# A change to a kernel

A Trainium2 kernel in Tile. Each change is traced through the code before it is run; then its result is given, and at the end why.

## The inputs

From the reference program:

~~~python
D_MODEL = 2048
BATCH = 1
SEQ = 256
DEPTH = 2
CHUNK = 64
N_META = 16
D_FF = 4 * D_MODEL
MIX_WIDTH = D_MODEL
POOL_WIDTH = MIX_WIDTH // 2
POOL_WINDOWS = (2, 4, 8, 16)
POOL_GROUP = POOL_WIDTH // len(POOL_WINDOWS)
SSM_WIDTH = MIX_WIDTH - POOL_WIDTH
SSM_GROUP_CH = 16
SSM_GROUPS = SSM_WIDTH // SSM_GROUP_CH
SSM_STATE = 64
DT_MIN = 0.001
DT_MAX = 0.1
HEAD_DIM = 128
N_HEADS = D_MODEL // HEAD_DIM
N_KV_HEADS = 4
KV_GROUP = N_HEADS // N_KV_HEADS
IDX_HEADS = 16
IDX_DIM = 64
ROPE_THETA = 500000.0
ROPE_FRAC = 4
TOPK_MAX = 256
Q_BLOCK = 128
EPS = 1e-6
N_EVEN = (DEPTH + 1) // 2
N_ODD = DEPTH // 2
Q_W = N_HEADS * HEAD_DIM
KV_W = N_KV_HEADS * HEAD_DIM
IQ_W = IDX_HEADS * IDX_DIM
C_IN_WIDTH = Q_W + 2 * KV_W + IQ_W + IDX_DIM + IDX_HEADS
kernel_name = 'hybrid_pool_s5_dsa_block'
_drawn_inputs = setup_inputs
def setup_inputs(seed: int = 0) -> dict:
    key = jax.random.key(seed)
    ks = jax.random.split(key, 24)
    f32 = jnp.float32
    def nrm(k, shape, s):
        return jax.random.normal(k, shape, f32) * s
    n_idx = jnp.arange(SSM_STATE, dtype=f32)
    return {
        'x': nrm(ks[0], (BATCH, SEQ, D_MODEL), 1.0),
        'meta': nrm(ks[1], (N_META, D_MODEL), 1.0),
        'norm_g': 1.0 + nrm(ks[2], (DEPTH, 4, D_MODEL), 0.02),
        'ab_w_in': nrm(ks[3], (N_EVEN, D_MODEL, MIX_WIDTH), D_MODEL ** -0.5),
        'pool_w': nrm(ks[4], (N_EVEN, len(POOL_WINDOWS), POOL_GROUP, POOL_GROUP), POOL_GROUP ** -0.5),
        'pool_scale': 1.0 + nrm(ks[5], (N_EVEN, POOL_WIDTH), 0.02),
        's5_lambda_re': -0.5 + nrm(ks[6], (N_EVEN, SSM_GROUPS, SSM_STATE), 0.01),
        's5_lambda_im': math.pi * n_idx + nrm(ks[7], (N_EVEN, SSM_GROUPS, SSM_STATE), 0.01),
        's5_log_dt': jax.random.uniform(ks[8], (N_EVEN, SSM_GROUPS), f32, math.log(DT_MIN), math.log(DT_MAX)),
        's5_b_re': nrm(ks[9], (N_EVEN, SSM_GROUPS, SSM_STATE, SSM_GROUP_CH), (2.0 * SSM_GROUP_CH) ** -0.5),
        's5_b_im': nrm(ks[10], (N_EVEN, SSM_GROUPS, SSM_STATE, SSM_GROUP_CH), (2.0 * SSM_GROUP_CH) ** -0.5),
        's5_c_re': nrm(ks[11], (N_EVEN, SSM_GROUPS, SSM_GROUP_CH, SSM_STATE), (2.0 * SSM_STATE) ** -0.5),
        's5_c_im': nrm(ks[12], (N_EVEN, SSM_GROUPS, SSM_GROUP_CH, SSM_STATE), (2.0 * SSM_STATE) ** -0.5),
        's5_d': nrm(ks[13], (N_EVEN, SSM_GROUPS, SSM_GROUP_CH), 1.0),
        's5_w_glu': nrm(ks[14], (N_EVEN, SSM_WIDTH, SSM_WIDTH), SSM_WIDTH ** -0.5),
        'ab_w_out': nrm(ks[15], (N_EVEN, MIX_WIDTH, D_MODEL), MIX_WIDTH ** -0.5),
        'c_w_in': nrm(ks[16], (N_ODD, D_MODEL, C_IN_WIDTH), D_MODEL ** -0.5),
        'c_w_out': nrm(ks[17], (N_ODD, Q_W, D_MODEL), Q_W ** -0.5),
        'mlp_w1': nrm(ks[18], (DEPTH, D_MODEL, D_FF), D_MODEL ** -0.5),
        'mlp_w2': nrm(ks[19], (DEPTH, D_FF, D_MODEL), D_FF ** -0.5),
    }
def setup_inputs(seed=0):
    import zlib
    import numpy as np
    out = dict(_drawn_inputs(seed))
    spreads = {}
    factors = {}
    for name, (base, spread) in spreads.items():
        noise = np.random.default_rng([zlib.crc32(name.encode()), seed]).standard_normal(out[name].shape)
        drawn = base * np.exp(spread * noise) if base else spread * noise
        out[name] = __import__('jax').numpy.asarray(drawn.astype(out[name].dtype))
    for name, factor in factors.items():
        out[name] = (out[name] * factor).astype(out[name].dtype)
    return out
~~~

## The kernel

This version passes the check below. Parts that the changes do not touch are left out, as marked.

~~~python
import math
from contextlib import ExitStack
import numpy as np
import concourse.bass as bass
import concourse.tile as tile
from concourse import mybir
F32 = mybir.dt.float32
F32R = mybir.dt.float32r
I32 = mybir.dt.int32
AF = mybir.ActivationFunctionType
ALU = mybir.AluOpType
AX = mybir.AxisListType.X
MULT, ADD, SUB, MAX = ALU.mult, ALU.add, ALU.subtract, ALU.max
T = 272
D = 2048
META = 16
CHUNK = 64
EPS = 1e-6
NCH = 16
WINDOWS = (2, 4, 8, 16)
L = 8
NK = T // L
NUNIT = 8
TOPK = 64
NH = 16
HD = 128
NEG = -3.0e38
MASKED = 1.0e30
MAGIC = 12582912.0
N_HALF = 684
def f32split(x, bits):
# ... lines 32 to 39 stand in the diff
        self.marks = []
    def mark(self, label):
        self.marks.append((label, self.last.ins.name))
    def next(self, what, size=1024):
        nc, i = self.nc, len(self.plan)
        self.plan.append(what)
        if i % 2 == 0:
            self.tile = self.raw.tile([128, 2048], F32, name="wraw")
            if i >= 8:
                nc.sync.dma_start(out=self.tile, in_=self.wall[i // 2])
        half = slice((i % 2) * 1024, (i % 2) * 1024 + 1024)
# ... lines 51 to 58 stand in the diff
def build(ctx, nc, tc, A, out, dbg=None, stop=None):
    vec, act, pe, sp, pool = nc.vector, nc.scalar, nc.tensor, nc.sync, nc.gpsimd
    sq = nc.gpsimd
    dbg = dbg or (lambda name, ap: None)
    keep = ctx.enter_context(tc.tile_pool(name="keep", bufs=1))
# ... lines 64 to 76 stand in the diff
    def load_h(q):
        sp.dma_start(out=h[q // 2][:, (q % 2) * 4:(q % 2) * 4 + 4, :], in_=A["hT"][:, 4 * q:4 * q + 4, :])
    load_h(0)
# ... lines 80 to 93 stand in the diff
        vec.scalar_tensor_tensor(out=out, in0=in0, scalar=scalar, in1=in1, op0=op0, op1=op1)
    def tsc(out, in0, s1, s2, op0, op1=None):
        if op1 is None:
            vec.tensor_scalar(out=out, in0=in0, scalar1=s1, scalar2=None, op0=op0)
        else:
            vec.tensor_scalar(out=out, in0=in0, scalar1=s1, scalar2=s2, op0=op0, op1=op1)
    def copy(out, in_, scale=1.0):
        act.activation(out=out, in_=in_, func=AF.Copy, scale=scale)
    def split(hi, lo, src):
        copy(hi, src)
        tt(lo, src, hi.bitcast(F32), SUB)
    def three(o, wh, wl, ah, al, first, last):
# ... lines 106 to 162 stand in the diff
        return hi, lo
    def acts(hl, t0=0, n=None):
        hi, lo = hl
        n = n or T - t0
        return lambda c: (hi[c // 8][:, c % 8, t0:t0 + n], lo[c // 8][:, c % 8, t0:t0 + n])
    def normed_split(layer, i, c, hl, t0=0):
        hi, lo = hl[0][c // 8][:, c % 8, t0:], hl[1][c // 8][:, c % 8, t0:]
# ... lines 170 to 178 stand in the diff
            tt(hx(c, t0), hx(c, t0), t[:, :n], ADD)
# ... lines 180 to 226 stand in the diff
        kd = dram.tile([NUNIT, 128, 15 * 16], F32, name="kd")
        qd = dram.tile([NUNIT, 128, 1024], F32, name="qd")
        lam = mx.tile([128, 3, 32], F32, name="lam")
        U = mx.tile([128, 64, NK], F32, name="U")
        S = mx.tile([128, NK, 64], F32, name="S")
        un = resid.tile([128, 8, T], F32, name="acc")
# ... lines 233 to 239 stand in the diff
            if q == 0:
                sp.dma_start(out=ident, in_=A["ident"])
                sp.dma_start(out=lam, in_=A["lam"])
                box["ps"] = ps1()
            for c in range(4 * q, 4 * q + 4):
                normed_split(0, 0, c, a)
            for c in range(4 * q, 4 * q + 4):
                x = tmp.tile([128, T], F32, name="sq", tag="t1", bufs=4)
                act.activation(out=x, in_=hx(c), func=AF.Square)
                for i in range(4):
                    pe.matmul(out=box["ps"][:w, i:i + 1], lhsT=x[:, i * w:i * w + w], rhs=ones[:, 0:1],
                              start=c == 0 and i == 0, stop=c == NCH - 1, skip_group_check=True)
            if q == 3:
# ... lines 253 to 278 stand in the diff
        up = resid.tile([128, 8, T], F32, name="acc")
# ... lines 280 to 286 stand in the diff
        psc = mx.tile([128, 8], F32, name="psc")
        sq.dma_start(out=psc, in_=A["pscale"])
        yp = [apool.tile([128, 8, T], F32R, name="a") for _ in range(2)]
        wp = None
        for g, win in enumerate(WINDOWS):
            u = up[:, 2 * g:2 * g + 2, :]
            cur, sh = u, 1
            while sh < win:
                nxt = tmp.tile([128, 2, T], F32, name="win", tag="t2", bufs=4)
                copy(nxt[:, :, :sh], cur[:, :, :sh])
# ... lines 297 to 307 left out
            pt = pt2()
# ... lines 309 to 313 left out
            for m in range(2):
                c = 2 * g + m
                copy(yp[0][:, c, :], pt[:, m, :T], scale=psc[:, c:c + 1])
                stt(yp[1][:, c, :], pt[:, m, :T], psc[:, c:c + 1], yp[0][:, c, :].bitcast(F32), MULT, SUB)
        dbg("yp_hi", yp[0].bitcast(F32))
        st.mark("pool_w")
        g2 = resid.tile([128, 8, T], F32, name="h")
        gl = [apool.tile([128, 8, T], F32R, name="a") for _ in range(2)]
        outs = y_out(mx, pw, st_tile, U, S, YI, qd, gl, g2)
        for _ in tabs:
            pass
        mix = [resid.tile([128, 8, T], F32, name="acc") for _ in range(2)]
        yget = lambda c: (yp[0][:, c, :], yp[1][:, c, :])
# ... lines 327 to 333 stand in the diff
        dbg("g2", g2)
        ys = [apool.tile([128, 8, T], F32R, name="a") for _ in range(2)]
        gget = lambda c: (gl[0][:, c, :], gl[1][:, c, :])
# ... lines 337 to 363 stand in the diff
        def t(dt=F32, w=32):
            if (n[0] % 1024) + w > 1024:
                n[0] += 1024 - n[0] % 1024
            x = space[n[0] // 1024][:, n[0] % 1024:n[0] % 1024 + w]
            n[0] += w
            return x.bitcast(dt) if dt != F32 else x
        def accurate_exp(x):
            k, r, p, ki, e = t(), t(), t(), t(I32), t()
            tsc(k, x, 1.0 / math.log(2.0), MAGIC, MULT, ADD)
            tsc(k, k, MAGIC, None, SUB)
# ... lines 374 to 452 left out
        vec.reciprocal(out=den, in_=den)
# ... lines 454 to 467 left out
        pr, pi = (t(w=288).rearrange("p (a m) -> p a m", m=9) for _ in range(2))
# ... lines 469 to 473 left out
        for m in (1, 2, 4):
# ... lines 475 to 483 left out
            tt(pi[:, :, o], xr, bi, MULT)
            tt(w, xi, br, MULT)
            tt(pi[:, :, o], pi[:, :, o], w, ADD)
        ard = mx.tile([128, 32, 2, 9], F32, name="ard")
        aix = mx.tile([128, 32, 2, 9], F32, name="aix")
        for i in range(2):
            vec.tensor_copy(ard[:, :, i, :], pr)
        vec.tensor_copy(aix[:, :, 0, :], pi)
        tsc(aix[:, :, 1, :], pi, -1.0, None, MULT)
        return f1, f2, ard, aix
# ... lines 494 to 506 stand in the diff
            f2u = f2[:, 4 * i:4 * i + 4, :].rearrange("p a r -> p (a r)")[:, :, None].to_broadcast([128, 8, 16])
            x1 = mx.tile([128, 8, 16], F32, name="x1", bufs=2)
            x2 = mx.tile([128, 8, 16], F32, name="x2", bufs=2)
            tt(x1, b, f1u, MULT)
            tt(x2, bs, f2u, MULT)
            tt(x1, x1, x2, ADD)
            copy(x2.rearrange("p (a r) c -> p a r c", r=2), x1.rearrange("p (a r) c -> p a r c", r=2)[:, :, ::-1, :])
            ad = ard[:, 4 * i:4 * i + 4].rearrange("p a r m -> p (a r) m")
            ax = aix[:, 4 * i:4 * i + 4].rearrange("p a r m -> p (a r) m")
            qf, wf = st_tile("q"), st_tile("w")
            q, w = (x.rearrange("p (a j c) -> p a j c", a=8, j=8) for x in (qf, wf))
# ... lines 518 to 540 stand in the diff
            p4, w4 = (x.rearrange("p (a j c) -> p a j c", a=8, j=8) for x in (p, w))
            tt(p4, ad[:, :, 8:0:-1][:, :, :, None].to_broadcast(sh), x1[:, :, None, :].to_broadcast(sh), MULT)
# ... lines 543 to 552 stand in the diff
                    x = 2 * (g // 2) + ri
                    o = 64 * (g % 2)
                    pe.matmul(out=ps[o:o + 64, NK * x:NK * x + NK], lhsT=m1[:, 128 * x + o:128 * x + o + 64],
                              rhs=U[:, 8 * i + g, :], start=True, stop=True)
            copy(S[:, :, 8 * i:8 * i + 8].rearrange("p k x -> p x k"),
                 ps[:, :8 * NK].rearrange("p (x k) -> p x k", k=NK))
        def toeplitz(p):
            tz = mx.tile([128, 2, 8, 128], F32, name="tz")
            src = kd[2 * p:2 * p + 2].rearrange("u (g c) x -> c (u g) x", c=16)
# ... lines 562 to 565 left out
        def inside(p, tz):
            for u in range(2):
                i = 2 * p + u
                py = ps1()
# ... lines 570 to 585 left out
                yield
        inside(3, tz)
    def y_out(mx, pw, st_tile, U, S, YI, qd, gl, g2):
        a8, x8 = pw[2][:, :, :, 8], pw[3][:, :, :, 8]
        qs = {}
# ... lines 591 to 615 stand in the diff
                pe.transpose(pd[:, NK * j:NK * j + NK], yt[:, j].rearrange("p g c -> p (g c)"), ident[:NK, :NK])
            y = tmp.tile([128, T], F32, name="y", tag="t1", bufs=4)
            copy(y.rearrange("p (k j) -> p j k", j=L), pd[:, :T].rearrange("p (j k) -> p j k", j=L))
            w = tmp.tile([128, T], F32, name="w", tag="t1", bufs=4)
            act.activation(out=w, in_=y, func=AF.Square)
            tsc(w, w, 0.044715, 1.0, MULT, ADD)
            tt(w, w, y, MULT)
            act.activation(out=w, in_=w, func=AF.Tanh, scale=math.sqrt(2.0 / math.pi))
            stt(g2[:, i, :], w, 1.0, y, ADD, MULT)
            copy(gl[0][:, i, :], g2[:, i, :], scale=0.5)
            stt(gl[1][:, i, :], g2[:, i, :], 0.5, gl[0][:, i, :].bitcast(F32), MULT, SUB)
        for k in range(1, NK - 1):
            hp = S[:, k - 1, :].rearrange("p (a r) -> p a r", r=2)
            hk = S[:, k, :].rearrange("p (a r) -> p a r", r=2)
            w1 = mx.tile([128, 32, 2], F32, name="w1", bufs=2)
            w2 = mx.tile([128, 32, 2], F32, name="w2", bufs=2)
# ... lines 632 to 647 left out
            if i % 2:
                yield
        turn(NUNIT - 1)
    def mixer1(a, at):
        aget = acts(a)
# ... lines 653 to 665 stand in the diff
        KI = slot[:, 6 * T:7 * T]
        V = at.tile([128, 3, 512], F32, name="V")
        rk = at.tile([32, 4, T], F32, name="rk", tag="xs", bufs=2)
        sp.dma_start(out=rk, in_=A["rope_k"])
# ... lines 670 to 689 stand in the diff
        for x in range(2):
            hi, lo = st.next(("c_in", 1024 * x, 8, 4096, 80), 640)
            for i in range(8):
                ah, al = aget(8 * x + i)
                three(pt[:80, :T], hi[:, 80 * i:80 * i + 80], lo[:, 80 * i:80 * i + 80], ah, al,
                      x == 0 and i == 0, x == 1 and i == 7)
        tt(KI[0:64], pt[0:64, :T], rb[0:64], MULT)
        tt(KI[64:80], pt[64:80, :T], rb[64:80], MULT)
        pt, = linear("c_in", [3], range(16), aget, T, col0=2048)
        kv_out(3, pt)
        sw = at.tile([32, 4, T], F32, name="sw", tag="xs", bufs=2)
        vec.stream_shuffle(out=sw, in_=K[0:32], mask=[(i + 16) % 32 for i in range(32)])
# ... lines 702 to 705 left out
        vec.stream_shuffle(out=sk, in_=KI[0:32], mask=[(i + 8) % 16 if i < 16 else i for i in range(32)])
# ... lines 707 to 715 left out
        def queries(col, hd, r0, nh):
            pt = pt2()
            for q in range(8):
                if q in (2, 4, 6):
                    yield
                hi, lo = st.next(("c_in", 256 * q, 2, col, 512))
                for i in range(2):
                    ah, al = aget(2 * q + i)
# ... lines 724 to 735 left out
            x1, x2 = v[:, :, :, 0:half], v[:, :, :, half:2 * half]
# ... lines 737 to 745 left out
        QI = resid.tile([128, 8, T], F32, name="acc")
        for g in range(2):
            *_, x = queries(3072 + 512 * g, 64, 16, 8)
            for p in range(2):
                pq = ps1()
                for i in range(2):
                    for t in range(2):
                        pe.transpose(pq[:, 256 * i + 128 * t:256 * i + 128 * t + 128],
                                     x[:, t, 128 * (2 * p + i):128 * (2 * p + i) + 128], ident)
                copy(QI[:, 4 * g + 2 * p:4 * g + 2 * p + 2, :256], pq.rearrange("p (i q) -> p i q", i=2))
        st.mark("kv+idx")
# ... lines 757 to 769 stand in the diff
                    stt(sc[:, t, :n], rl[:, t, :n], wi[:, t, hh:hh + 1], sc[:, t, :n], MULT, ADD)
        mk = tmp.tile([128, 2, T], F32, name="mk", tag="t2", bufs=4)
        sp.dma_start(out=mk, in_=A["mask"])
        wk = tmp.tile([128, 2, T], F32, name="wk", tag="t2", bufs=4)
        for t in range(2):
# ... lines 775 to 777 left out
            src = s
            for r in range(TOPK // 8):
# ... lines 780 to 782 left out
                src = w
            tt(s, w, s, ALU.is_equal)
            tsc(s, s, -MASKED, None, MULT)
        ao = [[at.tile([128, 256], F32R, name=f"ao{y}", tag="ao", bufs=32) for y in range(2)] for _ in range(NH)]
        qts = {}
        def project(g):
            for x in queries(512 * g, 128, 0, 4):
                yield
            for i in range(4):
                pq = ps1()
                for t in range(2):
                    pe.transpose(pq[:, 128 * t:128 * t + 128], x[:, t, 128 * i:128 * i + 128], ident)
                qt = at.tile([128, 256], F32, name="qt", bufs=5)
                copy(qt, pq[:, :256])
# ... lines 797 to 825 stand in the diff
            pe.matmul(out=po[:, 128:256], lhsT=V[:, 1, o], rhs=p0[:, 256:384], start=False, stop=False)
            pe.matmul(out=po[:, 0:128], lhsT=V[:16, 1, o], rhs=p1[:, 0:128], start=False, stop=False)
            pe.matmul(out=po[:, 128:256], lhsT=V[:16, 2, o], rhs=p1[:, 128:256], start=False, stop=True)
            hi, lo = ao[hh]
            copy(hi, po[:, :256])
            tt(lo, po[:, :256], hi.bitcast(F32), SUB)
        for _ in project(0):
            pass
        for g in range(4):
            nxt = project(g + 1) if g < 3 else iter(())
            for i in range(4):
                next(nxt, None)
                attend(4 * g + i)
            for _ in nxt:
# ... lines 840 to 855 stand in the diff
        if c % 4 == 3:
# ... lines 857 to 880 stand in the diff
    r = x.reshape((g // 2, 2 * n) + x.shape[2:])
    return np.moveaxis(r, 1, 0)
def layouts(x):
    f = np.float32
    o = {}
    tok = np.concatenate([x["meta"], x["x"][0]], 0)
    o["hT"] = np.ascontiguousarray(tok.T.reshape(NCH, 128, T).transpose(1, 0, 2))
    o["gT"] = np.ascontiguousarray(x["norm_g"].reshape(2, 4, NCH, 128).transpose(3, 0, 1, 2))
# ... lines 889 to 893 left out
    bc = np.stack([np.stack(v, 2) for v in ((br, bi), (bi, br), (cr, ci), (ci, cr))], 1)
    bc = bc.reshape(128, 4, NUNIT, 8, 16).transpose(2, 0, 1, 3, 4)
    o["bc"] = np.ascontiguousarray(bc)
    dk = np.zeros((16, NUNIT, 8, 16), f)
# ... lines 898 to 940 left out
def pack(plan, x):
    m = matrices(x)
    wall = np.zeros(((len(plan) + 1) // 2, 128, 2, 1024), np.float32)
# ... lines 944 to 949 left out
def kernel(**inputs):
# ... lines 951 to 956 left out
    A = {k: nc.dram_tensor(k, v.shape, F32, kind="ExternalInput").ap() for k, v in arrays.items()}
    A["wall"] = nc.dram_tensor("wall", (N_HALF // 2, 128, 2048), F32, kind="ExternalInput").ap()
# ... lines 959 to 966 left out
~~~

## The check

Each version is built for the chip and then run in the instruction-level simulator with its race detector on. The run must end, and the outputs must be finite and agree with the reference within bounds. A version can fail by a data race, a semaphore race, a deadlock, NaN or inf, wrong values, a read of memory that it has not written, or a refusal by the build. The simulator fills memory that was never written with NaN and refuses most reads of bytes that still belong to an earlier tile. Tile gives a tile its slot at its first write; tiles of one tag take their slots in the order in which the code first writes them, while other ready work may be reordered; a deadlock over slots is found when the kernel is built. The race detector takes semaphore waits and drains, with what follows from them, as order. Queue order serves between TensorE's matmuls and transposes, except in the row-tile case below; on another engine it does not order a compute instruction's write after an earlier compute instruction's read, whatever the distance. It also counts as data races, when nothing orders them, two engines on one PSUM bank and 32-partition quadrant, reads included; two matmuls from different row tiles of one tiling mode into one bank and quadrant; and two Pool instructions in which different Q7 cores both read or both write the same 16 partitions, the cores being counted from each operand's start partition. A wait on an engine's compute instruction covers its earlier compute instructions. Most reads of SBUF or PSUM bytes last written under another tensor's name are refused, padding included.

## Change 1, to the kernel above

~~~diff
--- before.py
+++ after.py
@@ -32,8 +32,8 @@
     m, e = math.frexp(x)
     return math.ldexp(math.floor(m * 2 ** bits) / 2 ** bits, e)
 class Stream:
-    def __init__(self, nc, wall, raw, hl):
-        self.nc, self.wall, self.raw, self.hl = nc, wall, raw, hl
+    def __init__(self, nc, wall, raw):
+        self.nc, self.wall, self.raw, self.hl = nc, wall, raw, None
         self.plan = []
         self.tile = None
         self.last = None
@@ -51,8 +51,8 @@
         src = self.tile[:, half]
         if i < 8:
             nc.sync.dma_start(out=src, in_=self.wall[i // 2][:, half])
-        hi = self.hl.tile([128, 1024], F32R, name="whi")
-        lo = self.hl.tile([128, 1024], F32R, name="wlo")
+        hi = self.hl.tile([128, 1024], F32R, name="whi", bufs=self.bufs)
+        lo = self.hl.tile([128, 1024], F32R, name="wlo", bufs=self.bufs)
         nc.scalar.activation(out=hi[:, :size], in_=src[:, :size], func=AF.Copy)
         nc.vector.tensor_tensor(out=lo[:, :size], in0=src[:, :size], in1=hi[:, :size].bitcast(F32), op=SUB)
         return hi, lo
@@ -64,13 +64,12 @@
     resid = ctx.enter_context(tc.tile_pool(name="resid", bufs=2))
     apool = ctx.enter_context(tc.tile_pool(name="apool", bufs=4))
     wr = ctx.enter_context(tc.tile_pool(name="wr", bufs=2))
-    whl = ctx.enter_context(tc.tile_pool(name="whl", bufs=6))
     small = ctx.enter_context(tc.tile_pool(name="small", bufs=3))
     tmp = ctx.enter_context(tc.tile_pool(name="tmp", bufs=4))
     mm = ctx.enter_context(tc.tile_pool(name="mm", bufs=2, space=bass.MemoryType.PSUM))
-    sd = ctx.enter_context(tc.tile_pool(name="sd", bufs=2, space=bass.MemoryType.PSUM))
+    sd = ctx.enter_context(tc.tile_pool(name="sd", bufs=4, space=bass.MemoryType.PSUM))
     dram = ctx.enter_context(tc.tile_pool(name="dram", bufs=1, space=bass.MemoryType.DRAM))
-    st = Stream(nc, A["wall"], wr, whl)
+    st = Stream(nc, A["wall"], wr)
     g_t = keep.tile([128, 2, 4, NCH], F32, name="g_t")
     sp.dma_start(out=g_t, in_=A["gT"])
     h = [resid.tile([128, 8, T], F32, name="h") for _ in range(2)]
@@ -80,14 +79,23 @@
     ident = keep.tile([128, 128], F32, name="ident")
     ones = keep.tile([128, 128], F32, name="ones")
     vec.memset(ones, 1.0)
+    eps = keep.tile([128, 1], F32, name="eps")
+    vec.memset(eps, EPS)
     def hx(c, t0=0):
         return h[c // 8][:, c % 8, t0:]
     def pt2():
         return mm.tile([128, 2, 512], F32, name="mm")
-    def sd2():
-        return sd.tile([128, 2, 512], F32, name="sd")
     def ps1():
-        return sd2()[:, 0, :]
+        return sd.tile([128, 512], F32, name="sd")
+    class Pair:
+        def __init__(self, wide):
+            self.t = [pt2()] if wide else [ps1(), ps1()]
+        def m(self, i):
+            return self.t[0][:, i, :] if len(self.t) == 1 else self.t[i]
+        def spans(self, n):
+            if len(self.t) == 1:
+                return [(0, 2, self.t[0][:, :, :n])]
+            return [(i, 1, x[:, None, :n]) for i, x in enumerate(self.t)]
     def tt(out, in0, in1, op):
         vec.tensor_tensor(out=out, in0=in0, in1=in1, op=op)
     def stt(out, in0, scalar, in1, op0, op1):
@@ -106,57 +114,75 @@
         pe.matmul(out=o, lhsT=wh, rhs=ah, start=first, stop=False)
         pe.matmul(out=o, lhsT=wh, rhs=al, start=False, stop=False)
         st.last = pe.matmul(out=o, lhsT=wl, rhs=ah, start=False, stop=last)
-    def linear(name, groups, kcs, actf, n, row0=0, col0=0, before=None):
-        pts = [pt2() if i < 2 else sd2() for i in range(len(groups))]
+    def linear(name, groups, kcs, actf, n, row0=0, col0=0, before=None, m_outer=False):
+        pts = [Pair(i < 2) for i in range(len(groups))]
         nq = len(kcs) // 4
+        def product(pt, w, q, i, m):
+            s = slice(i * 256 + m * 128, i * 256 + m * 128 + 128)
+            three(pt.m(m)[:, :n], w[0][:, s], w[1][:, s], *actf(kcs[4 * q + i]),
+                  q == 0 and i == 0, q == nq - 1 and i == 3)
+        ws = []
         for q in range(nq):
             if before:
                 before(q)
-            for gi, g in enumerate(groups):
-                hi, lo = st.next((name, row0 + q * 512, 4, col0 + g * 256, 256))
+            for pt, g in zip(pts, groups):
+                w = st.next((name, row0 + q * 512, 4, col0 + g * 256, 256))
+                ws.append(w)
                 for i in range(4):
-                    ah, al = actf(kcs[4 * q + i])
-                    for m in range(2):
-                        s = slice(i * 256 + m * 128, i * 256 + m * 128 + 128)
-                        three(pts[gi][:, m, :n], hi[:, s], lo[:, s], ah, al,
-                              q == 0 and i == 0, q == nq - 1 and i == 3)
+                    for m in range(1 if m_outer else 2):
+                        product(pt, w, q, i, m)
+        if m_outer:
+            for q in range(nq):
+                for i in range(4):
+                    product(pts[0], ws[q], q, i, 1)
         return pts
-    def rstd_of(acc, w, t0=0, n=4):
-        ps = ps1()
-        for i in range(n):
-            pe.matmul(out=ps[:w, i:i + 1], lhsT=acc[:, t0 + i * w:t0 + i * w + w], rhs=ones[:, 0:1],
-                      start=True, stop=True)
-        return rstd_from(ps, w, n)
+    class Sums:
+        def __init__(self, n, late=2):
+            self.n, self.late, self.squares = n, late, []
+            self.acc = small.tile([128, T], F32, name="sqacc", bufs=2)
+        def add(self, c, src):
+            n = self.n
+            if c == 0:
+                act.activation(out=self.acc[:, :n], in_=src, func=AF.Square)
+                return
+            sq = tmp.tile([128, T], F32, name="sq", tag="t1", bufs=4)
+            act.activation(out=sq[:, :n], in_=src, func=AF.Square)
+            if c < NCH - self.late:
+                tt(self.acc[:, :n], self.acc[:, :n], sq[:, :n], ADD)
+            else:
+                self.squares.append(sq)
+        def rstd(self, w, t0=0, runs=4):
+            ps = ps1()
+            parts = [self.acc] + self.squares
+            for j, x in enumerate(parts):
+                for i in range(runs):
+                    pe.matmul(out=ps[:w, i:i + 1], lhsT=x[:, t0 + i * w:t0 + i * w + w], rhs=ones[:, 0:1],
+                              start=j == 0 and i == 0, stop=j == len(parts) - 1, skip_group_check=True)
+            return rstd_from(ps, w, runs)
+        def bcast(self):
+            w = self.n // 4
+            return bcast(self.rstd(w), w)
+        def keep(self):
+            return keep_bcast(self.rstd(self.n // 4), self.n // 4)
     def rstd_from(ps, w, n=4):
         v, s, r, t = (small.tile([128, 4], F32, name=x)[:w, :n] for x in ("nv", "ns", "nr", "nt"))
+        act.activation(out=s, in_=ps[:w, :n], func=AF.Sqrt, bias=eps[:w], scale=1.0 / D)
         tsc(v, ps[:w, :n], 1.0 / D, EPS, MULT, ADD)
-        act.activation(out=s, in_=v, func=AF.Sqrt)
         vec.reciprocal(out=r, in_=s)
         stt(t, r, -0.5, r, MULT, MULT)
         tt(t, t, v, MULT)
         stt(r, t, 1.5, r, ADD, MULT)
         return r
     def bcast(r, w):
-        dg = small.tile([128, 4, w], F32, name="dg", tag="dg", bufs=1)[:w]
-        tt(dg, ident[:w, None, :w].to_broadcast([w, 4, w]), r[:, :, None].to_broadcast([w, 4, w]), MULT)
         ps = ps1()
-        pe.matmul(out=ps[:, :4 * w], lhsT=ones[:w, :], rhs=dg.rearrange("p a b -> p (a b)"), start=True, stop=True)
+        for i in range(4):
+            pe.matmul(out=ps[:, w * i:w * i + w], lhsT=r[:, i:i + 1].to_broadcast([w, 128]), rhs=ident[:w, :w],
+                      start=True, stop=True)
         return ps[:, :4 * w]
-    def new_acc():
-        return small.tile([128, T], F32, name="sqacc", bufs=2)
-    def sum_sq(acc, src, c, n):
-        if c == 0:
-            act.activation(out=acc[:, :n], in_=src, func=AF.Square)
-        else:
-            sq = tmp.tile([128, T], F32, name="sq", tag="t1", bufs=4)
-            act.activation(out=sq[:, :n], in_=src, func=AF.Square)
-            tt(acc[:, :n], acc[:, :n], sq[:, :n], ADD)
     def keep_bcast(r, w):
         o = small.tile([128, T], F32, name="rb", bufs=2)
         copy(o[:, :4 * w], bcast(r, w))
         return o
-    def keep_rstd(acc, n):
-        return keep_bcast(rstd_of(acc, n // 4), n // 4)
     def act_tiles():
         hi = [apool.tile([128, 8, T], F32R, name="a") for _ in range(2)]
         lo = [apool.tile([128, 8, T], F32R, name="a") for _ in range(2)]
@@ -170,9 +196,9 @@
         g = g_t[:, layer, i, c:c + 1]
         copy(hi, hx(c, t0), scale=g)
         stt(lo, hx(c, t0), g, hi.bitcast(F32), MULT, SUB)
-    def residual(layer, i, mix, acc, t0, after):
+    def residual(layer, i, mix, sums, t0, after):
         n = T - t0
-        b = bcast(rstd_of(acc, n // 4), n // 4)
+        b = sums.bcast()
         for c in range(NCH):
             t = tmp.tile([128, T], F32, name="rt", tag="t1", bufs=4)
             stt(t[:, :n], mix(c), g_t[:, layer, i, c:c + 1], b, MULT, MULT)
@@ -180,47 +206,50 @@
             after(c)
     def mlp(layer, a, t0, hpool):
         n = T - t0
-        acc = new_acc()
         aget = acts(a, t0, n)
         r = None
+        sums = Sums(n, 0)
         facc = [resid.tile([128, 8, T], F32, name="acc") for _ in range(2)]
         def fx(c):
             return facc[c // 8][:, c % 8, :n]
-        oacc = new_acc()
+        osums = Sums(n)
         w1, w2 = f"w1_{layer}", f"w2_{layer}"
+        def squares(q):
+            for c in range(max(0, 4 * q - 4), 4 * q):
+                sums.add(c, hx(c, t0))
         for b in range(4):
             fh = [hpool.tile([128, 8, T], F32R, name="f") for _ in range(2)]
             fl = [hpool.tile([128, 8, T], F32R, name="f") for _ in range(2)]
             sets = [[0, 1, 2]] + [[g] for g in range(3, 8)] if b == 0 else [[g] for g in range(8)]
             for gs in sets:
-                pts = linear(w1, gs, range(16), aget, n, col0=b * 2048)
+                pts = linear(w1, gs, range(16), aget, n, col0=b * 2048, before=squares if r is None else None)
                 if r is None:
-                    for c in range(NCH):
-                        sum_sq(acc, hx(c, t0), c, n)
-                    r = keep_rstd(acc, n)
+                    squares(4)
+                    r = sums.keep()
                 for g, pt in zip(gs, pts):
-                    c = 2 * g
-                    rl = tmp.tile([128, 2, T], F32, name="rl", tag="t2", bufs=4)
-                    stt(rl[:, :, :n], pt[:, :, :n], 0.0, r[:, None, :n].to_broadcast([128, 2, n]), MAX, MULT)
-                    act.activation(out=rl[:, :, :n], in_=rl[:, :, :n], func=AF.Square)
-                    hi = fh[c // 8][:, c % 8:c % 8 + 2, :n]
-                    lo = fl[c // 8][:, c % 8:c % 8 + 2, :n]
-                    split(hi, lo, rl[:, :, :n])
+                    for m, k, x in pt.spans(n):
+                        c = 2 * g + m
+                        rl = tmp.tile([128, 2, T], F32, name="rl", tag="t2", bufs=4)[:, :k, :n]
+                        stt(rl, x, 0.0, r[:, None, :n].to_broadcast([128, k, n]), MAX, MULT)
+                        act.activation(out=rl, in_=rl, func=AF.Square)
+                        split(fh[c // 8][:, c % 8:c % 8 + k, :n], fl[c // 8][:, c % 8:c % 8 + k, :n], rl)
             st.mark(f"w1 {b}")
             fget = acts((fh, fl), 0, n)
             for g in range(8):
-                pt, = linear(w2, [g], range(16), fget, n, row0=b * 2048)
+                last = b == 3 and g == 7
+                pt, = linear(w2, [g], range(16), fget, n, row0=b * 2048, m_outer=last)
                 c = 2 * g
                 o = facc[c // 8][:, c % 8:c % 8 + 2, :n]
-                if b == 0:
-                    copy(o, pt[:, :, :n])
-                else:
-                    tt(o, o, pt[:, :, :n], ADD)
-                if b == 3:
-                    for m in range(2):
-                        sum_sq(oacc, fx(c + m), c + m, n)
+                for m, k, x in [(0, 1, pt.m(0)[:, None, :n]), (1, 1, pt.m(1)[:, None, :n])] if last else pt.spans(n):
+                    if b == 0:
+                        copy(o[:, m:m + k], x)
+                    else:
+                        tt(o[:, m:m + k], o[:, m:m + k], x, ADD)
+                    if b == 3:
+                        for i in range(m, m + k):
+                            osums.add(c + i, fx(c + i))
             st.mark(f"w2 {b}")
-        return fx, oacc
+        return fx, osums
     def mixer0(mx):
         a = act_tiles()
         aget = acts(a)
@@ -233,7 +262,7 @@
         w = T // 4
         box = {}
         def st_tile(name):
-            return mx.tile([128, 1024], F32, name=name, tag="st", bufs=4)
+            return mx.tile([128, 1024], F32, name=name, tag="st", bufs=6)
         def prepare(q):
             if q < 3:
                 load_h(q + 1)
@@ -253,26 +282,27 @@
                 box["rb"] = keep_bcast(rstd_from(box["ps"], w), w)
         def u_out(gs, pts):
             for g, pt in zip(gs, pts):
-                tt(un[:, 2 * g:2 * g + 2, :], pt[:, :, :T], rb[:, None, :].to_broadcast([128, 2, T]), MULT)
+                for m, k, x in pt.spans(T):
+                    tt(un[:, 2 * g + m:2 * g + m + k, :], x, rb[:, None, :].to_broadcast([128, k, T]), MULT)
         def u_in(i):
-            pa = sd2()
-            for j in range(L):
-                pe.transpose(pa[:NK, j // 4, (j % 4) * 128:(j % 4) * 128 + 128], un[:, i, j::L], ident)
             ut = st_tile("ut")[:NK].rearrange("p (g j c) -> p j g c", g=8, j=L)
             for x in range(2):
-                copy(ut[:, 4 * x:4 * x + 4], pa[:NK, x, :].rearrange("p (j g c) -> p j g c", j=4, g=8))
+                pa = ps1()
+                for j in range(4):
+                    pe.transpose(pa[:NK, 128 * j:128 * j + 128], un[:, i, 4 * x + j::L], ident)
+                copy(ut[:, 4 * x:4 * x + 4], pa[:NK, :].rearrange("p (j g c) -> p j g c", j=4, g=8))
             ut = ut.rearrange("p j g c -> p g j c")
             pb = ps1()
             for g in range(8):
                 pe.transpose(pb[:, NK * g:NK * g + NK], ut[:, g].rearrange("p j c -> p (j c)"), ident[:NK, :NK])
             copy(U[:, 8 * i:8 * i + 8, :], pb[:, :8 * NK].rearrange("p (g k) -> p g k", k=NK))
-        gs = [0, 1, 2]
+        gs = [0, 1]
         pts = linear("ab_in", gs, range(16), aget, T, col0=1024, before=prepare)
         rb = box["rb"]
         u_out(gs, pts)
         pw = ssm_powers(mx, lam, st_tile)
-        pts = linear("ab_in", [3], range(16), aget, T, col0=1024)
-        u_out([3], pts)
+        for g in (2, 3):
+            u_out([g], linear("ab_in", [g], range(16), aget, T, col0=1024))
         st.mark("in_ssm")
         YI = resid.tile([128, 64, NK], F32, name="h")
         tabs = ssm_tables(mx, pw, st_tile, u_in, U, S, YI, kd, qd)
@@ -280,7 +310,7 @@
         for g in range(4):
             next(tabs)
             pt, = linear("ab_in", [g], range(16), aget, T)
-            tt(up[:, 2 * g:2 * g + 2, :], pt[:, :, :T], rb[:, None, :].to_broadcast([128, 2, T]), MULT)
+            tt(up[:, 2 * g:2 * g + 2, :], pt.t[0][:, :, :T], rb[:, None, :].to_broadcast([128, 2, T]), MULT)
         st.mark("in_pool")
         rc = mx.tile([128, 4, 16], F32, name="rc")
         sq.dma_start(out=rc, in_=A["rcount"])
@@ -327,7 +357,7 @@
         for g in range(8):
             next(outs, None)
             pt, = linear("ab_out", [g], range(8), yget, T)
-            copy(mix[g // 4][:, (2 * g) % 8:(2 * g) % 8 + 2, :], pt[:, :, :T])
+            copy(mix[g // 4][:, (2 * g) % 8:(2 * g) % 8 + 2, :], pt.t[0][:, :, :T])
         for _ in outs:
             pass
         st.mark("out1")
@@ -337,27 +367,29 @@
         for gs in ([0, 1, 2], [3]):
             pts = linear("glu", gs, range(8), gget, T)
             for g, pt in zip(gs, pts):
-                w2 = tmp.tile([128, 2, T], F32, name="rl", tag="t2", bufs=4)
-                act.activation(out=w2, in_=pt[:, :, :T], func=AF.Tanh, scale=0.5)
-                stt(w2, w2, 1.0, g2[:, 2 * g:2 * g + 2, :], ADD, MULT)
-                hi, lo = (y[:, 2 * g:2 * g + 2, :] for y in ys)
-                copy(hi, w2, scale=0.25)
-                stt(lo, w2, 0.25, hi.bitcast(F32), MULT, SUB)
+                for m, k, x in pt.spans(T):
+                    c = slice(2 * g + m, 2 * g + m + k)
+                    w2 = tmp.tile([128, 2, T], F32, name="rl", tag="t2", bufs=4)[:, :k]
+                    act.activation(out=w2, in_=x, func=AF.Tanh, scale=0.5)
+                    stt(w2, w2, 1.0, g2[:, c, :], ADD, MULT)
+                    hi, lo = (y[:, c, :] for y in ys)
+                    copy(hi, w2, scale=0.25)
+                    stt(lo, w2, 0.25, hi.bitcast(F32), MULT, SUB)
         dbg("ys_hi", ys[0].bitcast(F32))
         st.mark("glu")
         h[:] = [resid.tile([128, 8, T], F32, name="h") for _ in range(2)]
         for q in range(4):
             load_h(q)
-        macc = new_acc()
+        sums = Sums(T)
         yget2 = lambda c: (ys[0][:, c - 8, :], ys[1][:, c - 8, :])
         for g in range(8):
-            pt, = linear("ab_out", [g], range(8, 16), yget2, T, row0=1024)
+            pt, = linear("ab_out", [g], range(8, 16), yget2, T, row0=1024, m_outer=g == 7)
             o = mix[g // 4][:, (2 * g) % 8:(2 * g) % 8 + 2, :]
-            tt(o, o, pt[:, :, :T], ADD)
             for m in range(2):
-                sum_sq(macc, o[:, m, :], 2 * g + m, T)
+                tt(o[:, m, :], o[:, m, :], pt.m(m)[:, :T], ADD)
+                sums.add(2 * g + m, o[:, m, :])
         st.mark("out2")
-        return (lambda c: mix[c // 8][:, c % 8, :]), macc
+        return (lambda c: mix[c // 8][:, c % 8, :]), sums
     def ssm_powers(mx, lam, st_tile):
         space = [st_tile("pwa"), st_tile("pwb")]
         n = [0]
@@ -494,13 +526,15 @@
     def ssm_tables(mx, pw, st_tile, u_in, U, S, YI, kd, qd):
         f1, f2, ard, aix = pw
         kp = [mx.tile([128, 15 * 16], F32, name=f"kp{i}") for i in range(2)]
-        for x in kp:
-            pool.memset(x[:, :112], 0.0)
+        xb = [mx.tile([128, 8, 2, 16], F32, name=f"xb{i}") for i in range(2)]
+        for i in range(2):
+            pool.memset(kp[i][:, :112], 0.0)
+            pool.memset(xb[i], 0.0)
         sh = [128, 8, 8, 16]
         def first(i):
-            bc = mx.tile([128, 4, 8, 16], F32, name="bc")
+            bc = mx.tile([128, 4, 8, 16], F32, name="bc", bufs=2)
             sp.dma_start(out=bc, in_=A["bc"][i])
-            dk = mx.tile([16, 128], F32, name="dk")
+            dk = mx.tile([16, 128], F32, name="dk", bufs=2)
             sp.dma_start(out=dk, in_=A["dk"][:, i, :])
             b, bs, c, cw = (bc[:, x] for x in range(4))
             f1u = f1[:, 4 * i:4 * i + 4, :].rearrange("p a r -> p (a r)")[:, :, None].to_broadcast([128, 8, 16])
@@ -518,23 +552,22 @@
             tt(q, ad[:, :, 0:8, None].to_broadcast(sh), c[:, :, None, :].to_broadcast(sh), MULT)
             tt(w, ax[:, :, 0:8, None].to_broadcast(sh), cw[:, :, None, :].to_broadcast(sh), MULT)
             tt(qf, qf, wf, SUB)
-            sq.dma_start(out=qd[i], in_=qf)
-            kts = mx.tile([128, 4, 2, 16], F32, name="kts")
-            kt = sd2()
-            for x in range(4):
+            for g in range(2):
+                copy(xb[i % 2][64 * g:64 * g + 64, :, g, :], x1[64 * g:64 * g + 64])
+            kt = ps1()
+            for a in range(4):
                 for ri in range(2):
-                    for g in range(2):
-                        s = slice(64 * g, 64 * g + 64)
-                        pe.matmul(out=kt[:, g, 16 * x:16 * x + 16],
-                                  lhsT=q[s, 2 * x + ri].rearrange("p l c -> p (l c)"),
-                                  rhs=x1[s, 2 * x + ri, :], start=ri == 0, stop=ri == 1)
-            copy(kts.rearrange("p x g c -> p g x c"), kt[:, :, :64].rearrange("p g (x c) -> p g x c", c=16))
-            kts = kts.rearrange("p x g c -> p (x g c)")
+                    x = 2 * a + ri
+                    pe.matmul(out=kt[:, 32 * a:32 * a + 32], lhsT=qf[:, 128 * x:128 * x + 128],
+                              rhs=xb[i % 2][:, x].rearrange("p g c -> p (g c)"), start=ri == 0, stop=ri == 1)
+            kts = mx.tile([128, 128], F32, name="kts", bufs=2)
+            copy(kts, kt[:, :128])
+            act.dma_start(out=qd[i], in_=qf)
             tt(kts[:16, :], kts[:16, :], dk, ADD)
             kt2 = ps1()
             pe.transpose(kt2[:, :128], kts, ident)
             copy(kp[i % 2][:, 112:240], kt2[:, :128])
-            sq.dma_start(out=kd[i], in_=kp[i % 2])
+            act.dma_start(out=kd[i], in_=kp[i % 2])
             return x1, x2, ad, ax
         def second(i, x1, x2, ad, ax):
             p, w = st_tile("p"), st_tile("w")
@@ -543,10 +576,12 @@
             tt(w4, ax[:, :, 8:0:-1][:, :, :, None].to_broadcast(sh), x2[:, :, None, :].to_broadcast(sh), MULT)
             tt(p, p, w, ADD)
             m1 = st_tile("m1")
-            pm = sd2()
-            for y in range(8):
-                pe.transpose(pm[:, y // 4, 128 * (y % 4):128 * (y % 4) + 128], p[:, 128 * y:128 * y + 128], ident)
-            copy(m1, pm.rearrange("p a b -> p (a b)"))
+            for x in range(2):
+                pm = ps1()
+                for y in range(4):
+                    o = 512 * x + 128 * y
+                    pe.transpose(pm[:, 128 * y:128 * y + 128], p[:, o:o + 128], ident)
+                copy(m1[:, 512 * x:512 * x + 512], pm)
             ps = ps1()
             for g in range(8):
                 for ri in range(2):
@@ -591,25 +626,30 @@
         def load(i):
             qs[i] = st_tile("qq")
             sq.dma_start(out=qs[i], in_=qd[i])
+        hb = [mx.tile([128, 8, 2, NK - 1], F32, name=f"hb{i}") for i in range(2)]
+        for x in hb:
+            pool.memset(x, 0.0)
         def carry(i):
-            py = sd2()
-            for x in range(4):
+            x = hb[i % 2]
+            for g in range(2):
+                s = slice(64 * g, 64 * g + 64)
+                copy(x[s, :, g, :], S[s, 0:NK - 1, 8 * i:8 * i + 8].rearrange("p k x -> p x k"))
+            py = ps1()
+            w = 2 * (NK - 1)
+            for a in range(4):
                 for ri in range(2):
-                    y = 2 * x + ri
-                    for g in range(2):
-                        s = slice(64 * g, 64 * g + 64)
-                        pe.matmul(out=py[:, g, NK * x:NK * x + NK - 1], lhsT=qs[i][s, 128 * y:128 * y + 128],
-                                  rhs=S[s, 0:NK - 1, 8 * i + y], start=ri == 0, stop=ri == 1)
-            yv = YI[:, 8 * i:8 * i + 8, 1:].rearrange("p (x g) k -> p g x k", g=2)
-            for g in range(2):
-                tt(yv[:, g], yv[:, g], py[:, g, :4 * NK].rearrange("p (x k) -> p x k", k=NK)[:, :, :NK - 1], ADD)
+                    y = 2 * a + ri
+                    pe.matmul(out=py[:, w * a:w * a + w], lhsT=qs[i][:, 128 * y:128 * y + 128],
+                              rhs=x[:, y].rearrange("p g k -> p (g k)"), start=ri == 0, stop=ri == 1)
+            yv = YI[:, 8 * i:8 * i + 8, 1:]
+            tt(yv, yv, py[:, :4 * w].rearrange("p (g k) -> p g k", k=NK - 1), ADD)
         def turn(i):
-            pc = sd2()
-            for g in range(8):
-                pe.transpose(pc[:NK, g // 4, (g % 4) * 128:(g % 4) * 128 + 128], YI[:, 8 * i + g, :], ident)
             yt = st_tile("yt")[:NK].rearrange("p (j g c) -> p g j c", g=8, j=L)
             for x in range(2):
-                copy(yt[:, 4 * x:4 * x + 4], pc[:NK, x, :].rearrange("p (g j c) -> p g j c", g=4, j=8))
+                pc = ps1()
+                for g in range(4):
+                    pe.transpose(pc[:NK, 128 * g:128 * g + 128], YI[:, 8 * i + 4 * x + g, :], ident)
+                copy(yt[:, 4 * x:4 * x + 4], pc[:NK, :].rearrange("p (g j c) -> p g j c", g=4, j=8))
             yt = yt.rearrange("p g j c -> p j g c")
             pd = ps1()
             for j in range(L):
@@ -653,13 +693,15 @@
         scale = HD ** -0.5
         nkeys = (META + 128, T)
         gs = [0, 1, 2]
-        pts = linear("c_in", gs, range(16), aget, T, col0=2048)
-        acc = new_acc()
-        for c in range(NCH):
-            sum_sq(acc, hx(c), c, T)
-        rb = keep_rstd(acc, T)
+        sums = Sums(T, 0)
+        def squares(q):
+            for c in range(max(0, 4 * q - 4), 4 * q):
+                sums.add(c, hx(c))
+        pts = linear("c_in", gs, range(16), aget, T, col0=2048, before=squares)
+        squares(4)
+        rb = sums.keep()
         rq = small.tile([128, 2], F32, name="rq", bufs=1)
-        vec.tensor_copy(rq, rstd_of(acc, 128, META, 2))
+        vec.tensor_copy(rq, sums.rstd(128, META, 2))
         slot = resid.tile([128, 8 * T], F32, name="acc")
         K = slot[:, :4 * T].rearrange("p (h t) -> p h t", h=4)
         bias = slot[:, 4 * T:6 * T].rearrange("p (q t) -> p q t", q=2)
@@ -670,20 +712,21 @@
         rp = at.tile([128, 2, 2, 24], F32, name="rp")
         sp.dma_start(out=rp, in_=A["rope_q"])
         def kv_out(g, pt):
-            rbb = rb[:, None, :].to_broadcast([128, 2, T])
-            if g < 2:
-                tt(K[:, 2 * g:2 * g + 2, :], pt[:, :, :T], rbb, MULT)
-                return
-            vt = tmp.tile([128, 2, T], F32, name="vt", tag="t2", bufs=4)
-            tt(vt, pt[:, :, :T], rbb, MULT)
-            for m in range(2):
-                pv = ps1()
-                for c in range(3):
-                    n = min(128, T - 128 * c)
-                    pe.transpose(pv[:n, 128 * c:128 * c + 128], vt[:, m, 128 * c:128 * c + n], ident)
-                o = 256 * (g - 2) + 128 * m
-                copy(V[:, 0:2, o:o + 128], pv[:, 0:256].rearrange("p (c d) -> p c d", c=2))
-                copy(V[:16, 2, o:o + 128], pv[:16, 256:384])
+            for m, k, x in pt.spans(T):
+                rbb = rb[:, None, :].to_broadcast([128, k, T])
+                if g < 2:
+                    tt(K[:, 2 * g + m:2 * g + m + k, :], x, rbb, MULT)
+                    continue
+                vt = tmp.tile([128, 2, T], F32, name="vt", tag="t2", bufs=4)[:, :k]
+                tt(vt, x, rbb, MULT)
+                for i in range(k):
+                    pv = ps1()
+                    for c in range(3):
+                        n = min(128, T - 128 * c)
+                        pe.transpose(pv[:n, 128 * c:128 * c + 128], vt[:, i, 128 * c:128 * c + n], ident)
+                    o = 256 * (g - 2) + 128 * (m + i)
+                    copy(V[:, 0:2, o:o + 128], pv[:, 0:256].rearrange("p (c d) -> p c d", c=2))
+                    copy(V[:16, 2, o:o + 128], pv[:16, 256:384])
         for g, pt in zip(gs, pts):
             kv_out(g, pt)
         pt = pt2()[:, 0, :]
@@ -757,13 +800,13 @@
         sc = bias
         for hh in range(16):
             s = slice(64 * (hh % 2), 64 * (hh % 2) + 64)
-            pi = sd2()
             rl = tmp.tile([128, 2, T], F32, name="rl", tag="t2", bufs=4)
             for t in range(2):
                 n = nkeys[t]
-                pe.matmul(out=pi[:, t, :n], lhsT=QI[s, hh // 2, 128 * t:128 * t + 128], rhs=KI[s, :n],
+                pi = ps1()
+                pe.matmul(out=pi[:, :n], lhsT=QI[s, hh // 2, 128 * t:128 * t + 128], rhs=KI[s, :n],
                           start=True, stop=True)
-                act.activation(out=rl[:, t, :n], in_=pi[:, t, :n], func=AF.Relu)
+                act.activation(out=rl[:, t, :n], in_=pi[:, :n], func=AF.Relu)
                 if hh == 0:
                     tsc(sc[:, t, :n], rl[:, t, :n], wi[:, t, 0:1], None, MULT)
                 else:
@@ -797,29 +840,30 @@
                 qts[4 * g + i] = qt
         def attend(hh):
             qt, kv = qts[hh], hh // 4
-            pl = sd2()
             lg = tmp.tile([128, 2, T], F32, name="lg", tag="t2", bufs=4)
             sm = small.tile([128, 2, 4], F32, name="sm")
             for t in range(2):
                 n = nkeys[t]
                 x = lg[:, t, :n]
-                pe.matmul(out=pl[:, t, :n], lhsT=qt[:, 128 * t:128 * t + 128], rhs=K[:, kv, :n], start=True, stop=True)
-                vec.tensor_tensor_reduce(out=x, in0=pl[:, t, :n], in1=bias[:, t, :n], scale=1.0, scalar=NEG,
+                pl = ps1()
+                pe.matmul(out=pl[:, :n], lhsT=qt[:, 128 * t:128 * t + 128], rhs=K[:, kv, :n], start=True, stop=True)
+                vec.tensor_tensor_reduce(out=x, in0=pl[:, :n], in1=bias[:, t, :n], scale=1.0, scalar=NEG,
                                          op0=ADD, op1=MAX, accum_out=sm[:, t, 0:1])
                 tsc(sm[:, t, 1:2], sm[:, t, 0:1], -scale, None, MULT)
                 act.activation(out=x, in_=x, func=AF.Exp, bias=sm[:, t, 1:2], scale=scale, accum_out=sm[:, t, 2:3])
                 vec.reciprocal(out=sm[:, t, 3:4], in_=sm[:, t, 2:3])
                 tsc(x, x, sm[:, t, 3:4], None, MULT)
-            pp = sd2()
-            for t in range(2):
-                pe.transpose(pp[:, 0, 128 * t:128 * t + 128], lg[:, t, 0:128], ident)
-            pe.transpose(pp[:, 0, 256:384], lg[:, 1, 128:256], ident)
-            pe.transpose(pp[:16, 1, 0:128], lg[:, 0, 128:144], ident)
-            pe.transpose(pp[:16, 1, 128:256], lg[:, 1, 256:272], ident)
             p0 = tmp.tile([128, 384], F32, name="p0", tag="t2", bufs=4)
             p1 = at.tile([16, 256], F32, name="p1")
-            copy(p0, pp[:, 0, :384])
-            copy(p1, pp[:16, 1, :256])
+            pp = ps1()
+            for t in range(2):
+                pe.transpose(pp[:, 128 * t:128 * t + 128], lg[:, t, 0:128], ident)
+            pe.transpose(pp[:, 256:384], lg[:, 1, 128:256], ident)
+            copy(p0, pp[:, :384])
+            pp = ps1()
+            pe.transpose(pp[:16, 0:128], lg[:, 0, 128:144], ident)
+            pe.transpose(pp[:16, 128:256], lg[:, 1, 256:272], ident)
+            copy(p1, pp[:16, :256])
             po = ps1()
             o = slice(128 * kv, 128 * kv + 128)
             pe.matmul(out=po[:, 0:256], lhsT=V[:, 0, o], rhs=p0[:, 0:256], start=True, stop=False)
@@ -840,16 +884,16 @@
                 pass
         st.mark("attn")
         mix = [resid.tile([128, 8, T], F32, name="acc") for _ in range(2)]
-        macc = new_acc()
+        sums = Sums(256)
         for g in range(8):
-            pt, = linear("c_out", [g], range(16), lambda c: ao[c], 256)
+            pt, = linear("c_out", [g], range(16), lambda c: ao[c], 256, m_outer=g == 7)
             c = 2 * g
-            o = mix[c // 8][:, c % 8:c % 8 + 2, :256]
-            copy(o, pt[:, :, :256])
             for m in range(2):
-                sum_sq(macc, o[:, m, :], c + m, 256)
+                o = mix[c // 8][:, c % 8 + m, :256]
+                copy(o, pt.m(m)[:, :256])
+                sums.add(c + m, o)
         st.mark("c_out")
-        return (lambda c: mix[c // 8][:, c % 8, :256]), macc
+        return (lambda c: mix[c // 8][:, c % 8, :256]), sums
     def to_next(layer, i, a, t0=0):
         return lambda c: normed_split(layer, i, c, a, t0)
     def store(c):
@@ -857,24 +901,28 @@
             x = h[c // 8]
             sp.dma_start(out=out[:, c - 3:c + 1, :], in_=x[:, c % 8 - 3:c % 8 + 1, META:])
     with tc.tile_pool(name="mx", bufs=1) as mx:
-        mix, macc = mixer0(mx)
+        st.hl, st.bufs = mx, 4
+        mix, sums = mixer0(mx)
     a = act_tiles()
-    residual(0, 1, mix, macc, 0, to_next(0, 2, a))
+    residual(0, 1, mix, sums, 0, to_next(0, 2, a))
     with tc.tile_pool(name="hp", bufs=4) as hp:
-        f, facc = mlp(0, a, 0, hp)
+        st.hl, st.bufs = hp, 8
+        f, sums = mlp(0, a, 0, hp)
     a = act_tiles()
-    residual(0, 3, f, facc, 0, to_next(1, 0, a))
+    residual(0, 3, f, sums, 0, to_next(1, 0, a))
     dbg("h2a", h[0])
     dbg("h2b", h[1])
     with tc.tile_pool(name="at", bufs=1) as at:
-        mix, macc = mixer1(a, at)
+        st.hl, st.bufs = at, 6
+        mix, sums = mixer1(a, at)
     a = act_tiles()
-    residual(1, 1, mix, macc, META, to_next(1, 2, a, META))
+    residual(1, 1, mix, sums, META, to_next(1, 2, a, META))
     dbg("h3a", h[0])
     dbg("h3b", h[1])
     with tc.tile_pool(name="hp", bufs=4) as hp:
-        f, facc = mlp(1, a, META, hp)
-    residual(1, 3, f, facc, META, store)
+        st.hl, st.bufs = hp, 8
+        f, sums = mlp(1, a, META, hp)
+    residual(1, 3, f, sums, META, store)
     return st
 def pair_layout(x):
     g, n = x.shape[:2]
~~~

### Trace

1. The diff, hunk by hunk.
- `Stream`: weight halves `whi`/`wlo` come from `st.hl` with `bufs=self.bufs`.
- Pools: `whl` goes; PSUM `sd` becomes four one-bank tiles; `eps` is added; `Pair` wraps one `mm` tile or two `sd` tiles.
- `linear`: `Pair`s and `m_outer`. `Sums` replaces the accumulator helpers; `bcast` uses a broadcast stationary operand; `rstd_from` uses a Sqrt bias.
- `residual`, `mlp`, `mixer0`, `mixer1`: adapted to `Pair` and `Sums`.
- `ssm_tables`, `y_out`: block-diagonal `xb`, `hb`; `bc`, `dk`, `kts` get two slots; `st` has six; stores of `qd` and `kd` move to the ACT queue.
- Scores and `attend`: one-bank tiles. Tail: `st.hl, st.bufs` set to 4, 8, 6, 8.

2. PSUM total. `mm` is 2 slots of 2x512 fp32, 4096 bytes, so 4 banks. `sd` is 4 slots of 512 fp32, 4 banks. That is 8 of 8. The Trainium skill's PSUM page gives 8 banks of 2 KiB, so it fits exactly.

3. Can the `sd` slots deadlock? The widest holder is `linear` with three groups: two `mm` tiles and two `sd` tiles for the third `Pair`. In `mlp`, `sums.keep()` then needs one `sd` for `rstd` and one for `bcast`: four. A residual `b` from the previous phase is read by its sixteen `stt`s, all emitted earlier and needing no new PSUM, so it drains. In `mixer1` the same two are held, `keep` and `sums.rstd(128, META, 2)` rotate through the other two, then `kv_out(2, ...)` takes `pv` per half; each is freed by copies. In `mixer0` `gs = [0, 1]` holds only `mm`, with `box["ps"]` plus the `bcast` tile in `sd`. `attend` uses `pl`, `pl`, `pp`, `pp`, `po`, each consumed before the fifth is needed. No cycle.

4. Can weight slots deadlock under `m_outer`? `ws` keeps every half until the m=1 pass. For w2, `nq` = 4 with 8 slots; for `ab_out`, 8 chunks give `nq` = 2 with 4; for `c_out`, `nq` = 4 with 6. Each group fits. The order of tiles inside a tag follows the code, and no later half of the same pool follows these matmuls.

5. Does the stream order still match the packed weights? Every `next` appends to `plan`, and `pack(plan, x)` builds the wall from it. Splitting `[0,1,2],[3]` into `[0,1],[2],[3]` keeps 4 halves per group, 16 in all, so the count stays at the passing number against `N_HALF`.

6. `m_outer` sums. m=0 writes bank 0 with start at q=0,i=0 and stop at q=nq-1,i=3; then m=1 does so in bank 1. `tt(o[:, m], ..., pt.m(m))` for m=0 may run beside m=1, but in another bank. Both halves get 16 (or 8) chunks times three products. Consistent.

7. `Sums`. For `late=2`: c=0 squares into `acc`, c=1..13 are added, c=14 and 15 stay in `squares`. `rstd` has three parts. Only j=0,i=0 has `start`. By the PSUM page it clears the whole bank over the written quadrants (w=68: partitions 0 to 95), so column 1 of j=0 overwrites and j=1,2 accumulate. All use the same M, hence the same quadrants. For `late=0`, parts is `[acc]` alone. `squares(q)`: q=0 none, q=1 0..3, q=3 8..11, `squares(4)` 12..15: all sixteen. Columns: n=256 reads 0..255, `rstd(128, META, 2)` reads 16..271 of 272 written. No unwritten byte. Two `t1` slots are held until `rstd`; the following `rt` tiles can take the other two, and their `b` depends on the accumulator and those squares, not on any `rt` tile.

8. Two `sqacc` slots: in `mlp` `sums.acc` and `osums.acc`; the previous phase's is free after its `rstd` matmuls, which precede the residual. Closed.

9. `bcast`. out[p, j] = sum over k of r[k,i] * ident[k,j] = r[j,i], in columns w*i+j. Each matmul is a complete group with `start=True`; clearing bits leaves earlier columns' data. The stationary step is zero; the TensorE page's column-step range for fast weight load is -1,023 to 1,024, which contains 0, and fp32 does not use it. All four have K=w from partition 0, one row tile. Legal on what is stated. Method names `bcast` and `keep` in the class do not shadow the enclosing names from inside methods.

10. `rstd_from`: `bias=eps[:w]` is a [w,1] SBUF operand, memset before use; Sqrt(x/D+eps) equals the old value. ACT and VectorE both read `ps`; Tile serialises a same-bank pair.

11. `first(i)`. `xb` is zeroed by Pool, then g=0 fills partitions 0-63 column block 0, and g=1 partitions 64-127 block 1. The other blocks stay zero for good. The product over K=128 at `kt[:, 32a:32a+32]` gives order (a, g, c), 4x32 = 128 columns, the old `x g c` order. Groups for a=0..3 complete one after another, so a later clear harms none. `qf` is wholly written. `qd` and `kd` leave from ACT, an HWDGE issuer, same shapes and dtype; Tile tracks the DRAM tiles, so `load(i)` follows. `xb[i % 2]` rewritten at i+2 waits on the matmuls through Tile.

12. `carry`: `hb` [128,8,2,33], 66 columns, 4*66 = 264 in one bank. Column order (a, g, k) matches `YI[:, 8i:8i+8, 1:]` of [128,8,33]. Zeros come from the memset. One PSUM input in the `tt`. Right.

13. `u_in`, `second`, `turn`: each half of four 128-column transposes fills 512 columns of one bank, then is copied; `4 * x + j` with x=1,j=3 gives 7::8, 34 tokens. The same contents as before.

14. Space in `hp`, per partition: resid 34816, apool 34816, wr 16384, tmp 13056, sqacc and rb 4352, keep and small 2272, so 105696; f 34816 and weights 65536 give 206048. The limit is about 208 KiB by the SBUF page. Fits.

15. Space in `mx`, as a change: st +8192, xb +2048, bc +2048, dk +512, kts +512, hb +4224 = 17536; weights -16384; `dg` 4*68*4 = -1088; eps +32. Net +96. The visible absolute sum is 105696 for the shared pools plus 105632 in `mx`: lam, U, S 17792; rc, psc 288; ard, aix 4608; kp 1920; xb 2048; bc 4096; dk 1024; kts 1024; x1, x2 2048; tz 8192; w1, w2 1024; hb 4224; st 24576; weights 32768. The total is 211328, leaving about 1,500. Tiles in the left-out lines, such as those behind `f1` and `f2`, are not printed; two of 256 bytes would still fit. The printed lines do not exceed the limit, though this is the tightest place. `at` loses `dg` and keeps 6 slots, so it shrinks.

16. `Pair.spans` consumers: k=2 gives [128,2,n], k=1 gives [128,1,n], with `c % 8 + k` staying in range as c is even plus m. `kv_out(2)` writes V columns 0 and 128, `kv_out(3)` 256 and 384. `attend`'s `p1` reads the 16x256 that two transposes wrote. Scores from partitions 0 or 64 are different row tiles, but each `pi` bank holds one matmul and is reused only after its Relu.

17. Weighing: no access was found unordered or unwritten. The riskiest new access is the block-diagonal `rhs` in `first` and `carry`, closed by `pool.memset(xb[i], 0.0)` and `pool.memset(x, 0.0)`. The remaining doubt is the narrow `mx` space, where the net growth is 96 bytes. The forecast is a pass.

Verdict before the run: it passes the check (chance of passing: 83 in 100).

### Result

The version passed the check.

## Why change 1 passed

A near version read memory that it had not written, or went out of bounds:

~~~text
RuntimeError: Attempt to read data for sbuf tensor sqacc_4316 (id: 508) accessed memory that's uninitialized
~~~

From that version to this one:

~~~diff
--- before.py
+++ after.py
@@ -216,5 +216,5 @@
         w1, w2 = f"w1_{layer}", f"w2_{layer}"
         def squares(q):
-            for c in range(4 * q - 4, 4 * q):
+            for c in range(max(0, 4 * q - 4), 4 * q):
                 sums.add(c, hx(c, t0))
         for b in range(4):
@@ -696,5 +696,5 @@
         sums = Sums(T, 0)
         def squares(q):
-            for c in range(4 * q - 4, 4 * q):
+            for c in range(max(0, 4 * q - 4), 4 * q):
                 sums.add(c, hx(c))
         pts = linear("c_in", gs, range(16), aget, T, col0=2048, before=squares)
~~~

The version holds because every accumulator is first written by a square. `Sums.add` tests `if c == 0:`, writes `self.acc[:, :n]` and returns. Any other `c` below `NCH - self.late` runs `tt(self.acc[:, :n], self.acc[:, :n], sq[:, :n], ADD)`, which reads the accumulator.

`linear` calls `before(q)` from q = 0. With `range(max(0, 4 * q - 4), 4 * q)` that first call does nothing. The call at q = 1 takes c = 0 to 3, starting with the write, and `squares(4)` finishes with 12 to 15.

In the near version q = 0 gives `range(-4, 0)`. Python's negative indices make `hx(-4)` a legal read: `h[-1]`, column 4. Since c = -4 is neither 0 nor above the bound, the add reads `acc` before any write. The message names exactly that: "sbuf tensor sqacc_4316 ... accessed memory that's uninitialized". The deciding rule is the checker's refusal of unwritten bytes, from the message.

Both `squares` helpers had this fault. Likely the one in `mlp` is met first, since `mlp(0, a, 0, hp)` precedes `mixer1`; the message does not say which. The later c = 0 would have overwritten the sum, so by the code the final values could still have been right (not run).

On a chip. No chip run of this version is shown, and a pass in the simulator leaves that open.

The trace in hindsight. Step 7 decided it: "q=0 none, q=1 0..3, q=3 8..11, `squares(4)` 12..15", with c = 0 writing `acc` first. It ran the guarded range correctly but did not ask what the `max` prevents, and step 17 named the `xb` and `hb` memsets as riskiest instead.

The space sums recount: 206048 bytes in `hp`, 105632 visible in `mx`, 211328 in all, net growth 96.

Step 15 rested on tiles in left-out lines; the pass settles that they fit. It also settles the slot questions of steps 3 and 4 for the build, and the broadcast stationary operand of step 9 for the build and the simulator.

To carry over. When an accumulation is moved into a per-step callback that lags one step behind, run the callback for its first index: a negative range start can index legally and reach the add before the branch that initialises the accumulator.
